# A change to a kernel

A Trainium2 kernel in raw Bass. Each change is traced through the code before it is run; then its result is given, and at the end why.

## The inputs

From the reference program:

~~~python
D_MODEL = 2048
BATCH = 1
SEQ = 512
DEPTH = 1
CHUNK = 64
N_MIXERS = 2
EPS = 1e-6
SSM_EXPAND = 2
D_INNER = SSM_EXPAND * D_MODEL
SSM_HEADDIM = 64
SSM_HEADS = D_INNER // SSM_HEADDIM
SSM_GROUPS = 8
SSM_HEADS_PER_GROUP = SSM_HEADS // SSM_GROUPS
SSM_STATE = 128
SSM_CONV = 4
SSD_CHUNK = CHUNK
CONV_DIM = D_INNER + 2 * SSM_GROUPS * SSM_STATE
SSM_IN = D_INNER + CONV_DIM + SSM_HEADS
DT_MIN = 1e-3
DT_MAX = 1e-1
POOL_EXPAND = 2
D_POOL = POOL_EXPAND * D_MODEL
POOL_WINDOWS = (2, 4, 8, 16)
POOL_GROUPS = len(POOL_WINDOWS)
POOL_GROUP_DIM = D_POOL // POOL_GROUPS
D_MIX = D_MODEL
D_RNN = D_MIX // 2
RNN_BLOCKS = 16
RNN_BLOCK = D_RNN // RNN_BLOCKS
CONV_WIDTH = 4
LRU_C = 8.0
MLA_HEADS = 8
QK_NOPE = 128
QK_ROPE = 64
V_HEAD = 128
D_ATT = MLA_HEADS * V_HEAD
Q_LORA = 512
KV_LORA = 512
ROPE_THETA = 10000.0
Q_BLOCK = 128
IN_SPLITS = (D_RNN, D_RNN, Q_LORA, KV_LORA, QK_ROPE, D_ATT)
D_IN = D_RNN + D_RNN + Q_LORA + KV_LORA + QK_ROPE + D_ATT
ADA_SCALE = 0.5
def setup_inputs(seed=0):
    out = dict(first_inputs(seed))
    for name, value in second_inputs(seed + 1).items():
        if name != "x":
            out[name + "_2"] = value
    return out
def setup_inputs(seed=0):
    import zlib
    import numpy as np
    out = dict(_drawn_inputs(seed))
    spreads = {}
    factors = {'ssm_conv_b': 5.634,
     'b_ada_2': 5.668,
     'conv_b_2': 8.0,
     'b_rg_a_2': 200.0,
     'b_rg_x_2': 64.0,
     'q_a_norm_2': 8.0,
     'w_uq_2': 3.723,
     'kv_a_norm_2': 8.0,
     'q_norm_nope_2': 8.0,
     'q_norm_rope_2': 8.0,
     'k_norm_nope_2': 8.0,
     'k_norm_rope_2': 8.0,
     'w_rg_a_2': 2.772}
    for name, (base, spread) in spreads.items():
        noise = np.random.default_rng([zlib.crc32(name.encode()), seed]).standard_normal(out[name].shape)
        drawn = base * np.exp(spread * noise) if base else spread * noise
        out[name] = __import__('jax').numpy.asarray(drawn.astype(out[name].dtype))
    for name, factor in factors.items():
        out[name] = (out[name] * factor).astype(out[name].dtype)
    return out
~~~

## The kernel

This version passes the check below. Parts that the changes do not touch are left out, as marked.

~~~python
from contextlib import ExitStack
import numpy as np
import concourse.bass as bass
from concourse import mybir
F32 = mybir.dt.float32
F32R = mybir.dt.float32r
I32 = mybir.dt.int32
ALU = mybir.AluOpType
ACT = mybir.ActivationFunctionType
AX_X = mybir.AxisListType.X
P = 128
SEQ = 512
NT = SEQ // P
D = 2048
KB = D // P
# ... lines 16 to 29 left out
UKT = 4
UCOL = 256
UNIT = UKT * UCOL
UPP = KB // UKT
PANELS = 5
GU = PANELS * UPP
KR_UNITS = KB // UKT
ADA = 3 * D
# ... lines 38 to 45 left out
RNN_BLOCKS = 8
# ... lines 47 to 56 left out
TKT, TCOL = 2, 512
# ... lines 58 to 61 left out
OUT_PANELS = D // TCOL
# ... lines 63 to 65 left out
U_RNN = U_OUT1 + OUT_PANELS * OUT1_UPP
RNN_PANELS, QKV_PANELS, GA_PANELS = 8, 4, 4
U_QKV = U_RNN + RNN_PANELS * UPP
# ... lines 69 to 72 left out
U_END = U_OUT2 + OUT_PANELS * OUT2_UPP
# ... lines 74 to 77 left out
ROUND = 1.5 * 2 ** 23
PI32 = 3.1415925
TURN = (6.28125, 2.0 ** -9 - 2.0 ** -16, 2 * np.pi - 6.28125 - 2.0 ** -9 + 2.0 ** -16)
X_BANKS = 6
X_EARLY = 5
# ... lines 83 to 89 stand in the diff
Q_BANKS, K_BANKS = (4, 2), (3, 4)
def tile_bank(g, t):
    return t % 2 if g else FIRST_BANKS[t]
def head_and_rows(k):
    return k % 2, k // 2
# ... lines 95 to 102 left out
        self.eng, self.sem, self.n, self.base = eng, sem, 0, 0
    def done(self, instruction):
        instruction.then_inc(self.sem, 1)
        self.n += 1
# ... lines 107 to 117 left out
def build_program(nc, x, ln_g, final_g, ssm_w_in, ssm_conv_w, ssm_conv_b, ssm_dt_bias, ssm_a_log, ssm_d,
# ... lines 119 to 121 left out
    ctx = ExitStack()
    with ctx:
        sem_names = {}
        def sem(name):
            assert name not in sem_names
            sem_names[name] = ctx.enter_context(nc.semaphore(name))
            return sem_names[name]
        def sb(name, shape, dt=F32, scope=ctx):
            return scope.enter_context(nc.sbuf_tensor(name, shape, dt))
        cs_rows = nc.dram_tensor("cs_rows", (HEADS, SEQ), F32).ap()
        y_rows = nc.dram_tensor("y_rows", (D_INNER, SEQ), F32).ap()
        x1_rows = nc.dram_tensor("x1_rows", (SEQ, D), F32).ap()
        ada_part = nc.dram_tensor("ada_part", (P, ADA), F32).ap()
        ps = ctx.enter_context(nc.psum_tensor("ps", [P, 8, 512], F32))
# ... lines 136 to 139 left out
        ones = sb("ones", [P, P])
# ... lines 141 to 148 left out
        scope1 = ExitStack()
# ... lines 150 to 163 left out
        scope_x = ExitStack()
        xt = sb("xt", [P, NT, D], F32, scope_x)
        xjunk = sb("xjunk", [P, D], F32, scope_x)
# ... lines 167 to 176 left out
        scope_x.close()
        scope_g = ExitStack()
# ... lines 179 to 195 left out
        gz = sb("gz", [P, GB, SEQ], F32, scope_g)
        yt = sb("yt", [P, GB, SEQ], F32, scope_g)
        scope_g.close()
        scope1.close()
# ... lines 200 to 205 stand in the diff
                   for i in range(1)]
        y_in = sb("y_in", [P, 2, 2, SEQ], F32, scope_o)
        y_parts += [[sb(f"y_{what}{i}", [P, Y_HALF, SEQ], F32R, scope_o) for what in ("hi", "lo")]
                    for i in range(1, 2)]
        x1p = sb("x1p", [P, NT, TCOL], F32, scope_o)
        scope_o.close()
        def y_block(b, low):
            return y_parts[b // Y_HALF][low][:, b % Y_HALF, :]
        scope2 = ExitStack()
        scope_r = ExitStack()
        xr = sb("xr", [P, RNN_BLOCKS, SEQ], F32, scope_r)
        scope_r.close()
        yh_hi = sb("yh_hi", [P, RNN_BLOCKS, SEQ], F32R, scope2)
        ga = sb("ga", [P, RNN_BLOCKS, SEQ], F32, scope2)
        scope_q = ExitStack()
        qkvc = sb("qkvc", [P, 2 * LORA_KB, SEQ], F32, scope_q)
        scope_q.close()
        c_lo = sb("c_lo", [P, 2 * LORA_KB, SEQ], F32R, scope2)
        scope_f = ExitStack()
        gr = sb("gr", [P, RNN_BLOCKS, SEQ], F32, scope_f)
# ... lines 226 to 231 left out
        scope_f.close()
        scope_a = ExitStack()
        c_hi = sb("c_hi", [P, 2 * LORA_KB, SEQ], F32R, scope_a)
        scope_q = ExitStack()
# ... lines 236 to 238 left out
        scope_q.close()
        yh_lo = sb("yh_lo", [P, RNN_BLOCKS, SEQ], F32R, scope_a)
        scope_q = ExitStack()
        kv_even = sb("kv_even", [P, NT, 2, NOPE + VH], F32, scope_q)
        scope_q.close()
        xo = sb("xo", [P, NT, TCOL], F32, scope_a)
        kv_odd = sb("kv_odd", [P, NT, 2, NOPE + VH], F32, scope_a)
        kv_tok = (kv_even, kv_odd)
        scope_q = ExitStack()
        pt_even = sb("pt_even", [P, NT, SEQ], F32, scope_q)
        scope_q.close()
        oo = sb("oo", [P, NT, TCOL], F32, scope_a)
# ... lines 251 to 269 left out
        scope_a.close()
        scope2.close()
        latent_sq = (gd_sq[:], gr[:, 3, :])
        def y2_block(b, low):
            if b < RNN_BLOCKS:
                return (c_hi, c_lo)[low][:, b, :]
            return (yh_hi, yh_lo)[low][:, b - RNN_BLOCKS, :]
        scope_e = ExitStack()
        x1t = sb("x1t", [P, NT, D], F32, scope_e)
# ... lines 279 to 289 stand in the diff
        ra = [ysq[:, i * P:(i + 1) * P].rearrange("p (t n) -> p t n", t=NT) for i in range(3)]
        le = [ysq[:, 3 * P + i * RNN_BLOCKS:3 * P + (i + 1) * RNN_BLOCKS] for i in range(4)]
        scope_e2.close()
        consts_made = sem("consts_made")
        rows_zeroed = sem("rows_zeroed")
# ... lines 295 to 310 left out
        unit_used = sem("unit_used")
# ... lines 312 to 359 left out
        d_bank_freed = sem("d_bank_freed")
        x1_free = sem("x1_free")
        x1_added = sem("x1_added")
        x1_squared = sem("x1_squared")
        x1g_ready = sem("x1g_ready")
        x1g_squared = sem("x1g_squared")
# ... lines 366 to 371 stand in the diff
        gateb_landed = sem("gateb_landed")
        rope_in_landed = sem("rope_in_landed")
        ada_reduced = sem("ada_reduced")
        ada_cols_ready = sem("ada_cols_ready")
        xh_ready = sem("xh_ready")
        h_turned = sem("h_turned")
# ... lines 378 to 383 left out
        f_bank_freed = sem("f_bank_freed")
# ... lines 385 to 440 left out
        def unit_ap(ring, slot, cols_=UCOL):
            return ring[:, slot, 0:UKT * cols_].rearrange("p (k n) -> p k n", k=UKT)
# ... lines 443 to 453 left out
        def _(sp):
            for t in range(NT):
                sp.dma_start(xt[:, t, :], x[0, t * P:(t + 1) * P, :]).then_inc(x_landed[t], 16)
            for h in range(2):
                at = 2 * D_INNER + h * GROUPS * P
                sp.dma_start(unit_ap(w_raw, 0)[:, :, h * P:(h + 1) * P], w_in_rows[:, 0:UKT, at:at + P]
# ... lines 460 to 470 left out
            rows(ROW_SHIFT_B, b_ada_2[0, 0:2 * D].rearrange("(b c) -> b c", c=P))
# ... lines 472 to 483 left out
            def body(g, prev, cur):
                if not cur:
                    return
                for u in range(0 if prev else 1, GU):
# ... lines 488 to 491 left out
                    src = w_in_rows[:, kq * UKT:(kq + 1) * UKT, :]
# ... lines 493 to 521 left out
            def tok_view(ring, slot, n=TCOL):
                return ring[:, slot, 0:TKT * n].rearrange("p (k n) -> p k n", k=TKT)
            w_rows = ssm_w_out[0].rearrange("(k p) n -> p k n", p=P)
            def out1_units(i, us):
                at = i * TCOL
                for u in us:
                    if i == 0 and u < RING:
                        sp.wait_ge(lo_ready, U_OUT1 + u - RING + 1)
                        for k in range(TKT):
                            sp.dma_start(tok_view(w_raw, u)[:, k, :], w_rows[:, u * TKT + k, 0:TCOL]
                                         ).then_inc(raw_landed[u], 16)
                        continue
                    load(i * OUT1_UPP + (U_OUT1 + u - RING + 1), u % RING, tok_view(w_raw, u % RING),
                         w_rows[:, u * TKT:(u + 1) * TKT, at:at + TCOL])
# ... lines 536 to 540 left out
            def load_x1(i):
                at = i * TCOL
# ... lines 543 to 545 left out
                sp.dma_start(x1p[:], x_tok[:, :, at:at + TCOL]).then_inc(x_in_landed, 16)
            def load_ada(k):
# ... lines 548 to 552 left out
                sp.dma_start(y_in[:].rearrange("p j b n -> p (j b n)"), ada_part[:, k * D:(k + 1) * D]
                             ).then_inc(ada_in_landed, 16)
# ... lines 555 to 567 left out
            sp.sem_inc(x1_free, 16)
            sp.dma_start(gateb[:], final_g.partition_broadcast(P)).then_inc(gateb_landed, 16)
            load_x1(0)
            for i in range(1, OUT_PANELS):
# ... lines 572 to 578 left out
            def load_panel(i, unit, col):
                at = col if isinstance(col, int) else sp.snap(col)
                for u in range(UPP):
                    n = unit + u - RING + 1
                    load(n if isinstance(n, int) else sp.snap(n), u % RING, unit_ap(w_raw, u % RING),
                         w2_rows[:, u * UKT:(u + 1) * UKT, bass.ds(at, UCOL)])
            load_panel(0, U_RNN, 0)
            sp.wait_ge(unit_used, U_RNN - OUT1_UPP // 2)
            sp.wait_ge(x1_free, 16 * OUT_PANELS)
# ... lines 588 to 600 stand in the diff
                load_panel(i, i * UPP + U_QKV, i * UCOL + COL_QKV)
            for u in range(KR_UNITS):
                load(U_KR + u - RING + 1, u, unit_ap(w_raw, u, ROPE),
                     w2_rows[:, u * UKT:(u + 1) * UKT, COL_KR:COL_KR + ROPE])
            with sp.Fori(0, GA_PANELS) as i:
# ... lines 606 to 608 left out
            with sp.Fori(0, PAIRS) as i:
                for u in range(4):
                    cols_, rows_ = (2 * QH, uq_rows) if u < 2 else (TCOL, ukv_rows)
# ... lines 612 to 616 left out
            def out2_units(i, us):
                fixed = isinstance(i, int)
                at = i * TCOL if fixed else sp.snap(i * TCOL)
                for u in us:
                    n = i * OUT2_UPP + (U_OUT2 + u - RING + 1)
                    load(n if fixed else sp.snap(n), u % RING, tok_view(w_raw, u % RING),
                         w_rows[:, u * TKT:(u + 1) * TKT, bass.ds(at, TCOL)])
            def out2_rest(i):
                fixed = isinstance(i, int)
                at = i * TCOL if fixed else sp.snap(i * TCOL)
                sp.wait_ge(xo_free, i if fixed else sp.snap(i))
                sp.dma_start(xo[:], x1_tok[:, :, bass.ds(at, TCOL)]).then_inc(xo_landed, 16)
                out2_units(i, range(RING, OUT2_UPP))
            out2_units(0, range(OUT2_UPP))
            sp.wait_ge(unit_used, U_OUT2 + 1)
            sp.dma_start(xo[:], x1_tok[:, :, 0:TCOL]).then_inc(xo_landed, 16)
            out2_units(1, range(RING))
            with sp.Fori(1, OUT_PANELS - 1) as i:
                out2_rest(i)
                out2_units(i + 1, range(RING))
            out2_rest(OUT_PANELS - 1)
        @block.gpsimd
        def _(pool):
# ... lines 640 to 642 left out
            st.done(nc.gpsimd.memset(ones[:], 1.0))
# ... lines 644 to 646 left out
            st.done(nc.gpsimd.affine_select(out=tri[:], in_=ones[:], compare_op=ALU.is_ge, fill=0.0,
                                            base=0, pattern=[[1, P]], channel_multiplier=-1))
            st.done(nc.gpsimd.affine_select(out=halves[:], in_=ones[0:2, :], compare_op=ALU.is_ge, fill=0.0,
# ... lines 650 to 656 left out
            pool.sem_inc(consts_made, 1)
# ... lines 658 to 668 left out
            pool.sem_inc(yt_free, 1)
            def body(g, prev, cur):
# ... lines 671 to 683 left out
                if cur:
                    pool.wait_ge(ada_used, g * KB + KB)
                    pool.dma_start(columns(ada_part, g * ADA_COLS, ADA_COLS), ada_acc[:]).then_inc(ada_stored, 16)
                if prev:
# ... lines 688 to 690 left out
                    pool.sem_inc(yt_free, 1)
            walk(pool, body)
            pool.wait_ge(h_lo_ready, KB)
            pool.wait_ge(x1_free, 16 * (OUT_PANELS + 1))
            st.done(nc.gpsimd.memset(wblk[:], 0.0))
            st.wait()
            pool.sem_inc(gates_free, 1)
            def load_gates(j):
                pool.wait_ge(gates_free, j + 1)
                for kind, w in enumerate((w_rg_a_2, w_rg_x_2)):
# ... lines 701 to 704 left out
            for k, gain in enumerate((q_norm_nope_2, k_norm_nope_2)):
# ... lines 706 to 708 left out
            with pool.Fori(0, RNN_BLOCKS) as j:
                load_gates(j)
            pool.wait_ge(unit_used, U_PAIR)
            pool.wait_ge(rnn_done, RNN_BLOCKS)
# ... lines 713 to 718 left out
            for k, (table, half) in enumerate(((0, 0), (1, 1), (1, 0), (0, 1))):
# ... lines 720 to 740 left out
        def _(act):
# ... lines 742 to 758 left out
            def hi(g, u):
# ... lines 760 to 764 left out
                if not fixed or g or u >= RING:
                    act.wait_ge(unit_used, g * GU + u - RING + 1)
                nc.scalar.activation(w_hi[:, s, :], w_raw[:, s, :], ACT.Copy).then_inc(hi_ready, 1)
# ... lines 768 to 779 left out
            def dt_hi():
                act.wait_ge(dt_landed, 16 * 4)
                nc.scalar.activation(dt_w[:, :, 0, :], dt_raw[:], ACT.Copy).then_inc(dt_w_ready, 1)
# ... lines 783 to 790 left out
            def take_raw(g, j):
                act.wait_ge(unit_used, g * GU + (j + 1) * UPP)
# ... lines 793 to 820 left out
            def z_tanh(g, j):
                act.wait_ge(conv_done, g * 3 + 2 + j)
                act.wait_ge(unit_used, g * GU + (4 + j) * UPP)
# ... lines 824 to 876 left out
            def split_hi(unit, slot, landed):
                act.wait_ge(raw_landed[slot], landed * 16)
                act.wait_ge(unit_used, unit - RING + 1)
                nc.scalar.activation(w_hi[:, slot, :], w_raw[:, slot, :], ACT.Copy).then_inc(hi_ready, 1)
# ... lines 881 to 883 left out
            def y_hi(j):
                for b in (2 * j, 2 * j + 1):
                    if b % 2 == 0:
                        act.wait_ge(y_in_landed[j % 2], 16 * (j // 2 + 1))
                    if b == 0:
                        act.wait_ge(unit_used, U_OUT1 - UPP + 1)
                    if b == 2:
                        act.wait_ge(unit_used, U_OUT1)
                    nc.scalar.activation(y_block(b, 0), y_in[:, j % 2, b % 2, :], ACT.Copy,
# ... lines 893 to 904 left out
            def x1_squares(i):
# ... lines 906 to 914 left out
                act.dma_start(x1_tok[:, :, i * TCOL:(i + 1) * TCOL], x1p[:]).then_inc(x1_free, 16)
# ... lines 916 to 920 left out
            def x1_last_squares():
                i = OUT_PANELS - 1
# ... lines 923 to 936 left out
            x1_squares(0)
            for i in range(1, OUT_PANELS):
                last = i == OUT_PANELS - 1
                for u in range(RING, OUT1_UPP + RING - 2 * last):
# ... lines 941 to 946 stand in the diff
                nc.scalar.activation(r, r, ACT.Sqrt).then_inc(root_done, 1)
            act.wait_ge(x1_rms_ready, 1)
            for t in (2, 3):
                nc.scalar.activation(xh[:, t, 0:TCOL], x1t[:, t, 0:TCOL], ACT.Copy, scale=x1rr[:, t:t + 1]
                                     ).then_inc(xh_half_ready, 1)
            act.wait_ge(ada_cols_ready, 2)
            def modulate(kb):
                act.wait_ge(h_turned, kb + 1)
                if kb >= 4:
                    act.wait_ge(h_lo_ready, kb - 3)
# ... lines 957 to 962 stand in the diff
            make_h_hi(0)
            modulate(1)
            for kb in range(1, KB):
                if kb + 1 < KB:
                    modulate(kb + 1)
                make_h_hi(kb)
                if kb in (3, 7):
                    u = (kb + 1) // UKT + 1
                    split_hi(U_RNN + u, u, landed_before(U_RNN) + 1)
            act.wait_ge(h_turned, KB)
            act.wait_ge(xh_ready, NT * OUT_PANELS - 2)
            for u in range(UPP):
                if u == UPP - 1:
                    for n in range(2):
                        if n:
                            act.wait_ge(unit_used, U_RNN + UPP)
                        else:
                            act.wait_ge(f_bank_done, 1)
                        nc.scalar.activation(xr[:, n, :], ps[:, n, :], ACT.Copy).then_inc(f_bank_freed, 1)
                split_hi(U_RNN + RING + u, u, landed_before(U_RNN) + 2)
# ... lines 983 to 989 left out
            def kr_hi(u):
                act.wait_ge(raw_landed[u], (landed_before(U_KR) + 1) * 16)
                act.wait_ge(unit_used, U_KR + u - RING + 1)
                nc.scalar.activation(unit_ap(w_hi, u, 2 * ROPE)[:, :, 0:ROPE], unit_ap(w_raw, u, ROPE), ACT.Copy
                                     ).then_inc(hi_ready, 1)
            def make_c_hi(b):
                at = b + ROW_QA
                nc.scalar.activation(c_hi[:, bass.ds(b, 1), :].rearrange("p o n -> p (o n)"),
                                     qkvc[:, bass.ds(b, 1), :].rearrange("p o n -> p (o n)"), ACT.Copy,
                                     scale=cols[:, bass.ds(at, 1)]).then_inc(c_hi_ready, 1)
            def panels(part, unit, count, dst, lru=None, first=0):
                with act.Fori(first, count) as i:
                    for u in range(UPP):
                        if part == 3 and not first and u == 1:
                            act.wait_ge(latent_added, 2)
                            make_c_hi(i)
                        if u == UPP - 1:
                            act.wait_ge(f_bank_done, i + (part * 4 + 1))
                            nc.scalar.activation(dst[:, bass.ds(i * 2, 1), :], ps[:, 0:1, :], ACT.Copy
                                                 ).then_inc(f_bank_freed, 1)
                            act.wait_ge(unit_used, i * UPP + (unit + UPP))
                            nc.scalar.activation(dst[:, bass.ds(i * 2 + 1, 1), :], ps[:, 1:2, :], ACT.Copy
                                                 ).then_inc(f_bank_freed, 1)
                            if lru is not None:
                                act.wait_ge(var_ready, i + (lru + 1))
                                nc.scalar.activation(lt[4][:], lt[4][:], ACT.Sqrt).then_inc(dev_ready, 1)
                        if part == 2 and first:
# ... lines 1017 to 1019 left out
                        if part == 3 and first and u == 0:
                            act.wait_ge(rnn_done, RNN_BLOCKS - 1)
                            for b in range(LORA_KB - 1, 2 * LORA_KB - 1):
                                make_c_hi(b)
                        if lru is None:
# ... lines 1025 to 1037 left out
            panels(0, U_RNN, 4, xr, first=1)
            panels(1, U_RNN + 16, 4, gr)
            panels(2, U_QKV, 3, qkvc, 0)
            panels(2, U_QKV, 4, qkvc, 0, first=3)
            for u in range(RING):
                split_hi(U_GA + u, u, landed_before(U_GA) + 1)
                if u in (0, 2):
                    part = u // 2
                    if part:
                        act.wait_ge(latent_added, part)
                    else:
                        act.wait_ge(rnn_done, NT)
                        act.wait_ge(f_bank_freed, 2 * (RNN_PANELS + QKV_PANELS + 1))
                    nc.scalar.activation(gr[:, 0:LORA_KB, :], qkvc[:, part * LORA_KB:(part + 1) * LORA_KB, :], ACT.Square
# ... lines 1052 to 1056 left out
            act.wait_ge(rnn_done, RNN_BLOCKS)
# ... lines 1058 to 1060 left out
            def read_tile(g, t):
# ... lines 1062 to 1064 left out
                else:
                    act.wait_ge(unit_used, U_PAIR + g * 4 + t // 4 * 2 + 2)
                if t < 4:
# ... lines 1068 to 1071 left out
                    nc.scalar.activation(q_tok[:, t, :, :].rearrange("p h n -> p (h n)"), acc, ACT.Copy,
# ... lines 1073 to 1075 left out
                else:
                    r = rskv[:, t - 4:t - 3]
                    nc.scalar.activation(kv_tok[g % 2][:, t - 4, :, :].rearrange("p h n -> p (h n)"),
                                         ps[:, bank, :], ACT.Copy, scale=r)
# ... lines 1080 to 1083 left out
            def make_y2_hi(b):
                src = xr[:, b, :] if b < RNN_BLOCKS else ga[:, b - RNN_BLOCKS, :]
                if b >= RNN_BLOCKS:
                    act.wait_ge(head_read, b - RNN_BLOCKS + 1)
                    act.wait_ge(y2_lo_ready, b - RNN_BLOCKS + 1)
                nc.scalar.activation(y2_block(b, 0), src, ACT.Copy).then_inc(y2_hi_ready, 1)
            def turned(g):
# ... lines 1091 to 1110 left out
                nc.scalar.activation(qpt[:], ps[:, qpe_bank(g), :], ACT.Copy).then_inc(qk_ready, 1)
# ... lines 1112 to 1155 left out
            nc.scalar.activation(mask_r[:], maskn[:], ACT.Copy).then_inc(mask_ready, 1)
# ... lines 1157 to 1166 left out
            def out2_panel(i, last, first=0):
# ... lines 1168 to 1171 left out
                if last:
                    for t in range(NT):
                        act.wait_ge(o_ready, i + t + 1)
                        act.dma_start(out_tok[:, t, i * TCOL:(i + 1) * TCOL], oo[:, t, :]).then_inc(out_stored, 16)
                    return
                act.wait_ge(o_ready, i + 1)
                act.dma_start(out_tok[:, :, bass.ds(i * TCOL, TCOL)], oo[:]).then_inc(out_stored, 16)
# ... lines 1179 to 1182 left out
            act.wait_ge(out_stored, 16 * (OUT_PANELS + NT))
        @block.vector
        def _(dve):
# ... lines 1186 to 1219 left out
            def lo(g, u):
                s = u % RING
                dve.wait_ge(hi_ready, g * GU + u + 1)
                nc.vector.tensor_tensor(w_lo[:, s, :], w_raw[:, s, :], w_hi[:, s, :].bitcast(F32),
                                        ALU.subtract).then_inc(lo_ready, 1)
# ... lines 1225 to 1392 left out
            def body(g, prev, cur):
# ... lines 1394 to 1397 left out
                for u in range(GU):
# ... lines 1399 to 1414 left out
                    if prev and u == 0:
                        if not cur:
                            dve.wait_ge(z_acc_freed, 2 * GROUPS - 1)
                            dve.sem_inc(d_bank_freed, NT)
# ... lines 1419 to 1450 left out
            def split_lo(unit, slot):
                dve.wait_ge(hi_ready, unit + 1)
                nc.vector.tensor_tensor(w_lo[:, slot, :], w_raw[:, slot, :], w_hi[:, slot, :].bitcast(F32),
                                        ALU.subtract).then_inc(lo_ready, 1)
            def out1_lo(i, u):
                split_lo(i * OUT1_UPP + (U_OUT1 + u), u % RING)
            def y_lo(j):
                for b in (2 * j, 2 * j + 1):
                    dve.wait_ge(y_hi_ready, b + 1)
                    nc.vector.scalar_tensor_tensor(y_block(b, 1), y_in[:, j % 2, b % 2, :],
                                                   cols[:, ROW_NORM + b:ROW_NORM + b + 1],
                                                   y_block(b, 0).bitcast(F32), ALU.mult, ALU.subtract
# ... lines 1463 to 1482 left out
            def x1_panel(i):
                dve.wait_ge(x_in_landed, i * 16 + 16)
                for t in range(NT):
                    if t < NT - 1:
                        dve.wait_ge(d_bank_done, i * (NT - 1) + t + 1)
                    else:
                        dve.wait_ge(unit_used, i * OUT1_UPP + (U_OUT1 + OUT1_UPP))
# ... lines 1490 to 1492 left out
                    dve.sem_inc(d_bank_freed, 1)
                    if i == OUT_PANELS - 1:
                        if t == 0:
                            dve.wait_ge(unit_used, U_RNN - OUT1_UPP // 2)
                        nc.vector.tensor_tensor(xh[:, t, LAST_X1:], x1p[:, t, :], gateb[:, LAST_X1:], ALU.mult
                                                ).then_inc(x1g_ready, 1)
            def x1_gain(i):
                if i == 0:
                    dve.wait_ge(gateb_landed, 16)
                for t in range(NT):
                    dve.wait_ge(x1_squared, i * NT + (t + 1))
                    nc.vector.tensor_tensor(x1p[:, t, :], x1p[:, t, :], gateb[:, i * TCOL:(i + 1) * TCOL], ALU.mult
                                            ).then_inc(x1g_ready, 1)
            def x1_sum(i):
                dve.wait_ge(x1g_squared, i * NT + NT)
                for k, s_ in enumerate((x1ss, x1gs)):
                    part = x1_part[:, k, :]
                    if i == 0:
                        ins = nc.vector.tensor_copy(s_, part)
                    else:
                        ins = nc.vector.tensor_tensor(s_, s_, part, ALU.add)
# ... lines 1514 to 1520 left out
            def ada_cols(k):
                dve.wait_ge(ada_reduced, k + 1)
                col = (shc, scc)[k]
                at = (ROW_SHIFT_B, ROW_SCALE_B)[k]
                nc.vector.scalar_tensor_tensor(col, ps[:, 7, k * KB:(k + 1) * KB], float(k), cols[:, at:at + KB], ALU.add, ALU.add
                                               ).then_inc(ada_cols_ready, 1)
            for i in range(1, OUT_PANELS):
                dve.wait_ge(x1_summed, i)
                for u in range(RING, OUT1_UPP + RING):
# ... lines 1530 to 1535 stand in the diff
                    out1_lo(i, u)
# ... lines 1537 to 1543 stand in the diff
            st.done(nc.vector.tensor_scalar(x1rr, x1ss, EPS / D, EPS * EPS, ALU.mult, ALU.add))
            st.done(mean_eps(x1rs, x1ss, D))
            dve.wait_ge(x1g_squared, NT * OUT_PANELS)
# ... lines 1547 to 1556 stand in the diff
                if c == OUT_PANELS - 1 and t == 0:
                    dve.wait_ge(x1_free, 16 * (OUT_PANELS + 1))
                src = x1t[:, t, at] if c < OUT_PANELS - 1 else xh[:, t, at]
# ... lines 1560 to 1573 stand in the diff
                if kb in (UKT, 2 * UKT):
# ... lines 1575 to 1585 stand in the diff
                st.done(nc.vector.tensor_copy(lconst[:, k, :], cols[:, ROW_CONV2_W + 8 * k:ROW_CONV2_W + 8 * k + 8]))
            st.done(nc.vector.tensor_copy(lconst[:, 4, :], cols[:, ROW_CONV2_B:ROW_CONV2_B + 8]))
            for k, at in ((5, ROW_RG_A), (6, ROW_RG_X)):
                st.done(nc.vector.tensor_scalar(lconst[:, k, :], cols[:, at:at + 8], 0.5, None, ALU.mult))
            lam = cols[:, ROW_LRU:ROW_LRU + 8]
# ... lines 1591 to 1623 left out
            for part in TURN:
                st.wait()
                st.done(nc.vector.scalar_tensor_tensor(ra[0][:], ra[1][:], -part, ra[0][:], ALU.mult, ALU.add))
# ... lines 1627 to 1636 left out
            def kr_lo(u):
                dve.wait_ge(hi_ready, U_KR + u + 1)
                w = unit_ap(w_hi, u, 2 * ROPE)
                nc.vector.tensor_tensor(w[:, :, ROPE:], unit_ap(w_raw, u, ROPE), w[:, :, 0:ROPE].bitcast(F32),
                                        ALU.subtract).then_inc(lo_ready, 1)
            def make_c_lo(b):
# ... lines 1643 to 1645 left out
                nc.vector.scalar_tensor_tensor(c, src, cols[:, bass.ds(at, 1)], hi_.bitcast(F32),
                                               ALU.mult, ALU.subtract).then_inc(c_lo_ready, 1)
            def panels(unit, count, lru=None, first=0, conv=True, late=None):
                steps = LRU_STEPS - (0 if conv else CONV_STEPS) + (0 if late is None else LATE_STEPS)
                with dve.Fori(first, count) as i:
                    if lru is not None:
# ... lines 1652 to 1656 left out
                    for u in range(UPP):
                        if unit == U_QKV and first and u == 3:
                            kr_lo(u)
                        if lru is not None and u == 3:
                            lru_tail(xb, gb, n)
                        if lru is not None and conv and u == 0:
# ... lines 1663 to 1672 left out
                        if late is not None and u == 2:
                            late()
                        if lru is not None and u == 1:
                            lru_logs(gb, n)
                if lru is not None:
# ... lines 1678 to 1690 left out
            def lru_logs(gb, n):
# ... lines 1692 to 1698 left out
                nc.vector.scalar_tensor_tensor(lt[4][:], lt[1][:], 2.0, lt[3][:], ALU.mult, ALU.subtract
# ... lines 1700 to 1710 left out
                nc.vector.tensor_tensor(lt[4][:], lt[4][:], lt[5][:], ALU.subtract).then_inc(var_ready, 1)
# ... lines 1712 to 1722 left out
            for u in range(RING):
# ... lines 1724 to 1726 left out
                if u in (1, 3):
                    part = u // 2
                    dve.wait_ge(latent_squared, part + 1)
# ... lines 1730 to 1733 left out
            dve.wait_ge(unit_used, U_GA)
            nc.vector.tensor_copy(ysq[:], ps[:, 2, :]).then_inc(kr_taken, 1)
            def kr_sums():
# ... lines 1737 to 1751 left out
                dve.sem_inc(root_asked, 1)
# ... lines 1753 to 1787 left out
            def k_sums(g):
# ... lines 1789 to 1795 left out
                dve.sem_inc(root_asked, 1)
# ... lines 1797 to 1926 left out
            dve.sem_inc(z_bank_freed, NT)
            for b in range(KB - 2, KB):
                make_y2_lo(b)
            dve.sem_inc(out_stored, 16)
            def out2_panel(i, last, first=0):
                for u in range(first, OUT2_UPP):
                    if u == OUT2_UPP - 1:
                        dve.wait_ge(xo_landed, i * 16 + 16)
                        dve.wait_ge(out_stored, i * 16 + 16)
                        for t in range(NT):
                            if t < NT - 1:
                                dve.wait_ge(z_bank_done, i * (NT - 1) + t + 1)
                            else:
                                dve.wait_ge(unit_used, i * OUT2_UPP + (U_OUT2 + OUT2_UPP))
# ... lines 1941 to 1947 left out
                        if not last:
                            dve.wait_ge(o_ready, i + 1)
                            dve.sem_inc(xo_free, 1)
# ... lines 1951 to 1957 left out
        def _(pe):
# ... lines 1959 to 1969 left out
            def keep_running(turns):
                for _ in range(turns):
                    nc.tensor.transpose(ps[:, 1, 0:P], ident[:], ident[:])
# ... lines 1973 to 2025 left out
            def project(g, u):
# ... lines 2027 to 2041 left out
                for n in range(2):
                    for k in range(UKT):
                        kb = kq * UKT + k
# ... lines 2045 to 2049 left out
                        if first and p == 0 and n == 0 and kb < 2 * UKT - X_EARLY:
                            turn_block(X_EARLY + kb)
                mm.then_inc(unit_used, 1)
# ... lines 2053 to 2081 left out
            def body(g, prev, cur):
                gp = g - 1
                for u in range(GU):
# ... lines 2085 to 2088 left out
                    if not prev and u < 2:
                        for kb in range((u + 2) * UKT, (u + 3) * UKT):
# ... lines 2091 to 2107 left out
            def tok_unit(unit_wait, slot, n, lhs, kb0, first, last, freed=None, done=None):
                pe.wait_ge(lo_ready, unit_wait)
                for t in range(NT):
                    if first and freed is not None:
# ... lines 2112 to 2117 left out
                    if last and done is not None and t < NT - 1:
                        mm.then_inc(done, 1)
                mm.then_inc(unit_used, 1)
            def blocks(tensors):
                return [lambda b, a=a: a[:, b, :] for a in tensors]
            def out1_unit(i, u):
                pe.wait_ge(y_lo_ready, (u + 1) * TKT)
                tok_unit(i * OUT1_UPP + (U_OUT1 + u + 1), u % RING, TCOL,
                         [lambda b: y_block(b, 0), lambda b: y_block(b, 1)], u * TKT,
                         u == 0, u == OUT1_UPP - 1,
                         lambda t: pe.wait_ge(d_bank_freed, i * NT + t + 1), d_bank_done)
            walk(pe, body)
            for u in range(len(LAST_SCAN), OUT1_UPP):
                if u == Y_HALF // TKT + 3:
                    pe.wait_ge(y_squared, 2)
                    for t in range(NT):
                        mm = nc.tensor.matmul(ps[:, 4, t:t + 1], ysq[:, t * P:(t + 1) * P], ones[:, 0:1],
                                              start=True, stop=True)
                    mm.then_inc(ysq_summed, 1)
                out1_unit(0, u)
            def ada_piece(k):
                pe.wait_ge(ada_in_landed, 16 * (k + 1))
                for b in range(KB):
# ... lines 2141 to 2148 stand in the diff
                    nc.tensor.transpose(ps[:, 6, 0:P], ident[:], ident[:])
            for i in range(1, OUT_PANELS):
                for u in range(OUT1_UPP):
                    out1_unit(i, u)
# ... lines 2153 to 2159 stand in the diff
                if kb == 0:
                    pe.wait_ge(xh_half_ready, 2)
                if kb >= 4:
                    pe.wait_ge(h_lo_ready, kb - 3)
# ... lines 2164 to 2167 left out
            def first_panel(u):
                pe.wait_ge(lo_ready, U_RNN + u + 1)
                for n in range(2):
                    if u == 0:
                        pe.wait_ge(f_bank_freed, n + 1)
                    for k in range(UKT):
                        kb = u * UKT + k
# ... lines 2175 to 2178 left out
                        if n == 0 and kb + UKT < KB:
                            turn_x1(kb + UKT)
                    if n == 0 and u == UPP - 1:
                        mm.then_inc(f_bank_done, 1)
                mm.then_inc(unit_used, 1)
            for kb in range(UKT):
# ... lines 2185 to 2196 stand in the diff
                        pe.wait_ge(lo_ready, i * UPP + (unit + u + 1))
                        for n in range(2):
                            if u == 0:
                                pe.wait_ge(f_bank_freed, i * 2 + (part * 8 + n + 1))
                            for k in range(UKT):
                                kb = u * UKT + k
# ... lines 2203 to 2207 left out
                        mm.then_inc(unit_used, 1)
                        if lru is not None and u == 1:
# ... lines 2210 to 2216 left out
            panels(0, U_RNN, 4, first=1)
            panels(1, U_RNN + 16, 4)
            panels(2, U_QKV, 4, 0)
            for u in range(KR_UNITS):
                pe.wait_ge(lo_ready, U_KR + u + 1)
                for k in range(UKT):
                    kb = u * UKT + k
# ... lines 2224 to 2229 left out
                mm.then_inc(unit_used, 1)
# ... lines 2231 to 2235 left out
            def sum_latents():
                for part in range(2):
                    pe.wait_ge(latent_added, part + 1)
                    for t in range(NT):
                        mm = nc.tensor.matmul(ps[:, 6, part * NT + t:part * NT + t + 1],
                                              latent_sq[part][:, t * P:(t + 1) * P], ones[:, 0:1], start=True, stop=True)
# ... lines 2242 to 2246 left out
            def turn_kpe():
# ... lines 2248 to 2253 left out
                pe.sem_inc(pe_turned, 1)
            def tile(g, t):
# ... lines 2256 to 2262 left out
                elif t == 1:
                    pe.wait_ge(gates_free, RNN_BLOCKS + 1)
                elif t == 4:
                    pe.wait_ge(f_bank_freed, 34)
                    pe.wait_ge(latent_rms_ready, 1)
                n = 2 * QH if q else TCOL
# ... lines 2269 to 2277 left out
                else:
                    mm.then_inc(unit_used, 2)
            def score(p, j):
# ... lines 2281 to 2286 left out
                for h, bank in enumerate(banks):
# ... lines 2288 to 2291 left out
                for h, bank in enumerate(banks):
# ... lines 2293 to 2315 left out
            def turn_q_tok(g):
# ... lines 2317 to 2319 left out
                for h, bank in enumerate(Q_BANKS):
# ... lines 2321 to 2341 left out
            def out2_tiles(count):
                for _ in range(count):
# ... lines 2344 to 2354 left out
                    if t == NT - 1:
                        mm.then_inc(unit_used, 1)
# ... lines 2357 to 2458 left out
~~~

## The check

Each version is built for the chip and then run in the instruction-level simulator with its race detector on. The run must end, and the outputs must be finite and agree with the reference within bounds. A version can fail by a data race, a semaphore race, a deadlock, NaN or inf, wrong values, a read of memory that it has not written, or a refusal by the build. The simulator fills memory that was never written with NaN and refuses most reads of bytes that still belong to an earlier tile.

## Change 1, to the kernel above

~~~diff
--- before.py
+++ after.py
@@ -83,7 +83,7 @@
 LAST_SCAN = (1, 2, 4, 5, 7, 8, 10, 11, 13)
 ADA_AT = 6
 LAST_X1 = (OUT_PANELS - 1) * TCOL
-GATE_BANKS = (2, 3, 6, 7)
+GATE_BANKS = (0, 1, 2, 3)
 Z_BANK = (2, 6)
 ADA_SLOTS = (*range(1, 14), 15, 18, 19)
 FIRST_BANKS = (2, 4, 3, 5, 0, 1, 6, 7)
@@ -200,6 +200,9 @@
         gateb = sb("gateb", [P, D])
         rope_t = sb("rope_t", [P, 2, NT, ROPE // 2])
         lconst = sb("lconst", [P, 8, RNN_BLOCKS])
+        scope_w = ExitStack()
+        ones_r = sb("ones_r", [P, P], F32R, scope_w)
+        scope_w.close()
         kr_tok = sb("kr_tok", [P, NT, ROPE])
         scope_o = ExitStack()
         y_parts = [[sb(f"y_{what}{i}", [P, Y_HALF, SEQ], F32R, scope_o) for what in ("hi", "lo")]
@@ -279,11 +282,14 @@
         xh = sb("xh", [P, NT, D], F32, scope_e)
         scope_e.close()
         scope_e2 = ExitStack()
-        sb("under_gate", [P, RNN_BLOCKS * SEQ], F32, scope_e2)
+        sb("under_gate", [P, 9 * D], F32, scope_e2)
         gate_in = sb("gate_in", [P, D], F32, scope_e2)
-        sb("under_h_mod", [P, 2 * NT * D + 2 * KB * SEQ - RNN_BLOCKS * SEQ - D], F32, scope_e2)
+        gate_hi = sb("gate_hi", [P, D], F32R, scope_e2)
+        gate_lo = sb("gate_lo", [P, D], F32R, scope_e2)
+        sb("under_h_mod", [P, 2 * NT * D + 2 * KB * SEQ - 12 * D], F32, scope_e2)
         h_mod = sb("h_mod", [P, 4, SEQ], F32, scope_e2)
-        sb("under_x1p", [P, NT * TCOL], F32, scope_e2)
+        gate_kept = sb("gate_kept", [P, 2, 512], F32, scope_e2)
+        sb("under_x1p", [P, NT * TCOL - D // 2], F32, scope_e2)
         rt_i = sb("rt_i", [P, NT], I32, scope_e2)
         rt_f = sb("rt_f", [P, NT], F32, scope_e2)
         invf = sb("invf", [P, ROPE // 2], F32, scope_e2)
@@ -366,6 +372,7 @@
         x1_summed = sem("x1_summed")
         x1t_landed = sem("x1t_landed")
         ada_in_landed = sem("ada_in_landed")
+        gate_split = sem("gate_split")
         gate_summed = sem("gate_summed")
         x1_rms_ready = sem("x1_rms_ready")
         xh_half_ready = sem("xh_half_ready")
@@ -588,13 +595,13 @@
             for t in range(NT):
                 sp.dma_start(x1t[:, t, 0:D - TCOL], x1_rows[t * P:(t + 1) * P, 0:D - TCOL]
                              ).then_inc(x1t_landed, 16)
+            sp.wait_ge(unit_used, U_RNN - 6)
+            sp.dma_start(gate_in[:], ada_part[:, 2 * D:]).then_inc(ada_in_landed, 16)
             sp.dma_start(rt_i[:], positions_2[0].rearrange("(t p) -> p t", p=P),
                          allow_slow_non_contiguous=True).then_inc(rope_in_landed, 16)
             sp.dma_start(invf[:], inv_freq.partition_broadcast(P)).then_inc(rope_in_landed, 16)
             sp.wait_ge(x1g_ready, NT * OUT_PANELS)
             sp.dma_start(gateb[:], b_ada_2[0, 2 * D:].partition_broadcast(P)).then_inc(gateb_landed, 16)
-            sp.wait_ge(xh_ready, NT * OUT_PANELS - 2)
-            sp.dma_start(gate_in[:], ada_part[:, 2 * D:]).then_inc(ada_in_landed, 16)
             with sp.Fori(1, RNN_PANELS) as i:
                 load_panel(i, i * UPP + U_RNN, i * UCOL)
             with sp.Fori(0, QKV_PANELS) as i:
@@ -941,6 +948,10 @@
                     out1_hi(i, u)
                 if not last:
                     x1_squares(i)
+            act.wait_ge(ada_in_landed, 16 * 3)
+            act.wait_ge(unit_used, U_RNN - 4)
+            nc.scalar.activation(ones_r[:], ones[:], ACT.Copy)
+            nc.scalar.activation(gate_hi[:], gate_in[:], ACT.Copy).then_inc(gate_split, 1)
             x1_last_squares()
             act.wait_ge(root_asked, 2)
             for r in (x1rr, x1rs):
@@ -957,6 +968,8 @@
                 nc.scalar.activation(h_mod[:, kb % 4, :], ps[:, 4 + kb % 4, :], ACT.Identity,
                                      bias=shc[:, kb:kb + 1], scale=scc[:, kb:kb + 1]).then_inc(h_mod_ready, 1)
             def make_h_hi(kb):
+                if kb == UKT:
+                    act.wait_ge(gate_summed, 1)
                 act.wait_ge(h_mod_ready, kb + 1)
                 nc.scalar.activation(h_hi[:, kb, :], h_mod[:, kb % 4, :], ACT.Copy).then_inc(h_hi_ready, 1)
             modulate(0)
@@ -1530,6 +1543,11 @@
                     if i == 1 and u == RING + ADA_AT + 2:
                         ada_cols(0)
                     if u == OUT1_UPP + RING - (2 if i == OUT_PANELS - 1 else 1):
+                        if i == OUT_PANELS - 1:
+                            dve.wait_ge(gate_split, 1)
+                            dve.wait_ge(unit_used, U_RNN - 2)
+                            nc.vector.tensor_tensor(gate_lo[:], gate_in[:], gate_hi[:].bitcast(F32), ALU.subtract
+                                                    ).then_inc(gate_split, 1)
                         x1_panel(i)
                         if i == OUT_PANELS - 1:
                             break
@@ -1537,7 +1555,6 @@
                 if i < OUT_PANELS - 1:
                     x1_gain(i)
                     x1_sum(i)
-            dve.sem_inc(f_bank_freed, 2)
             dve.wait_ge(x1_squared, NT * OUT_PANELS)
             st.done(nc.vector.tensor_tensor(x1ss, x1ss, x1_part[:, 0, :], ALU.add))
             st.wait()
@@ -1547,10 +1564,10 @@
             st.done(nc.vector.tensor_tensor(x1gs, x1gs, x1_part[:, 1, :], ALU.add))
             st.wait()
             nc.vector.scalar_tensor_tensor(x1rr, x1gs, 1.0 / D, x1rr, ALU.mult, ALU.add).then_inc(root_asked, 1)
-            ada_cols(1)
             dve.wait_ge(root_done, NT + 2)
             dve.wait_ge(x1t_landed, 16 * NT)
             nc.vector.reciprocal(x1rr, x1rr).then_inc(x1_rms_ready, 1)
+            ada_cols(1)
             dve.wait_ge(x1_rms_ready, 1)
             def scale_x1(c, t):
                 at = slice(c * TCOL, (c + 1) * TCOL)
@@ -1560,14 +1577,20 @@
                 nc.vector.tensor_scalar(xh[:, t, at], src, x1rr[:, t:t + 1], None, ALU.mult).then_inc(xh_ready, 1)
             for t in range(2):
                 scale_x1(0, t)
-            for t in range(NT):
+            dve.wait_ge(gate_summed, 1)
+            for n in range(2):
+                nc.vector.tensor_copy(gate_kept[:, n, :], ps[:, GATE_BANKS[n], :]).then_inc(f_bank_freed, 1)
+            for t in range(2):
                 scale_x1(1, t)
             for kb in range(KB):
                 if kb == 4:
                     dve.wait_ge(root_done, NT + 3)
                     st.done(nc.vector.reciprocal(x1rs, x1rs))
-                if kb < KB - 8:
-                    scale_x1(kb // 4 + 2, kb % 4)
+                if kb == 1:
+                    for t in range(2, NT):
+                        scale_x1(1, t)
+                if 1 <= kb <= KB - 8:
+                    scale_x1((kb - 1) // 4 + 2, (kb - 1) % 4)
                 dve.wait_ge(h_hi_ready, kb + 1)
                 nc.vector.tensor_tensor(h_lo[:, kb, :], h_mod[:, kb % 4, :], h_hi[:, kb, :].bitcast(F32),
                                         ALU.subtract).then_inc(h_lo_ready, 1)
@@ -1575,11 +1598,12 @@
                     split_lo(U_RNN + kb // UKT + 1, kb // UKT + 1)
             for u in range(UPP):
                 split_lo(U_RNN + RING + u, u)
-            dve.wait_ge(gate_summed, 1)
+            dve.wait_ge(f_bank_freed, 2)
             dve.wait_ge(gateb_landed, 32)
             for j, b in enumerate(GATE_BANKS):
                 at = slice(j * 512, (j + 1) * 512)
-                st.done(nc.vector.tensor_tensor(gateb[:, at], gateb[:, at], ps[:, b, :], ALU.add))
+                st.done(nc.vector.tensor_tensor(gateb[:, at], gateb[:, at],
+                                                gate_kept[:, j, :] if j < 2 else ps[:, b, :], ALU.add))
             st.wait()
             dve.sem_inc(gate_summed, 1)
             for k in range(TAPS):
@@ -2141,8 +2165,6 @@
                     mm = nc.tensor.matmul(ps[:, 7, k * KB + b:k * KB + b + 1],
                                           y_in[:, b // 8, b // 4 % 2, b % 4 * P:(b % 4 + 1) * P], ones[:, 0:1],
                                           start=True, stop=True)
-                    if k and b % 2:
-                        keep_running(1)
                 mm.then_inc(ada_reduced, 1)
             def keep_running(turns):
                 for _ in range(turns):
@@ -2153,7 +2175,14 @@
                     if i == 1 and u == ADA_AT:
                         ada_piece(0)
             ada_piece(1)
-            keep_running(12)
+            pe.wait_ge(gate_split, 2)
+            pe.wait_ge(d_bank_freed, NT * (OUT_PANELS + 1))
+            for j, b in enumerate(GATE_BANKS):
+                for part in (gate_hi, gate_lo):
+                    mm = nc.tensor.matmul(ps[:, b, :], ones_r[:], part[:, j * 512:(j + 1) * 512],
+                                          start=part is gate_hi, stop=part is gate_lo)
+            mm.then_inc(gate_summed, 1)
+            keep_running(4)
             pe.wait_ge(ada_cols_ready, 2)
             def turn_x1(kb):
                 pe.wait_ge(xh_ready, kb // 4 * NT + 2)
@@ -2185,12 +2214,7 @@
                 turn_x1(kb)
             for u in range(UPP):
                 first_panel(u)
-            pe.wait_ge(ada_in_landed, 16 * 3)
             pe.wait_ge(h_lo_ready, KB)
-            pe.wait_ge(d_bank_freed, NT * (OUT_PANELS + 1))
-            for j, b in enumerate(GATE_BANKS):
-                mm = nc.tensor.matmul(ps[:, b, :], ones[:], gate_in[:, j * 512:(j + 1) * 512], start=True, stop=True)
-            mm.then_inc(gate_summed, 1)
             def panels(part, unit, count, lru=None, first=0):
                 with pe.Fori(first, count) as i:
                     for u in range(UPP):
~~~

### Trace

1. Hunks, in order.
- GATE_BANKS goes from (2,3,6,7) to (0,1,2,3).
- `ones_r` (F32R) is laid under `kr_tok`.
- `gate_in` moves to float offset 9*D. `gate_hi`, `gate_lo` and `gate_kept` are new.
- New semaphore `gate_split`.
- SP: the `gate_in` DMA now follows `unit_used >= U_RNN - 6`; the `xh_ready` wait goes.
- ACT makes `ones_r` and `gate_hi`, and waits on `gate_summed` at kb 4.
- DVE makes `gate_lo` and copies banks 0 and 1, raising `f_bank_freed`. The `xh` scaling order and the place of `ada_cols(1)` change.
- PE: the gate matmul moves ahead of the first panel, as a hi/lo pair; filler transposes are cut.

2. Layout. The old scope_e2 prefix was 8*512 + D + (8D + 8D - 8*512 - D) = 16D. The new one is 9D + 3D + (16D - 12D) = 16D, so `h_mod` stays. Afterwards D/2 + (D - D/2) = D, so `rt_i` stays. `ones_r` takes 128 floats under `kr_tok`'s NT*ROPE = 256, so no space grows.

3. Which live bytes lie under `gate_in`, `gate_hi` and `gate_lo`? Several declarations are left out. If scope_o starts at the same base with Y_HALF = 16, then y_hi0 is 0..4D, y_lo0 4D..8D, `y_in` 8D..9D, y_hi1 9D..13D, y_lo1 13D..17D and `x1p` 17D..18D. The names `under_h_mod` and `under_x1p` fit that. The new tiles are then y blocks 16-19, 20-23 and 24-27.

4. Are those blocks spent? An out1 unit takes TKT = 2 blocks and a panel 16 units. `U_RNN - 6` means 10 units of the last panel are done, so blocks 0-19. `U_RNN - 4` gives 0-23, and `U_RNN - 2` gives 0-27. PE completes matmuls in program order. Each overwrite is covered exactly.

5. `h_hi` blocks 4-15 seem to cover the three gate tiles, as `if kb == UKT: act.wait_ge(gate_summed, 1)` suggests. PE raises that count only after `gate_split >= 2` and the matmuls, so the split and its readers are over before kb 4.

6. Operands: `ones_r` and both parts are F32R, the moving width is 512 and the output is one bank. Start is on hi and stop on lo, one group per bank. `ones_r` has no increment of its own; the next ACT instruction carries `gate_split`. The Trainium skill describes the ScalarE queue as strict FIFO, but that does not itself state write-completion order, so a small doubt stays.

7. PSUM banks 0-3: PE waits `d_bank_freed >= 20`, that is NT initially plus 4 per panel over four panels, so `x1_panel(3)` has finished reading. The later `keep_running` writes bank 6 and the turns use banks 4-7. `first_panel` needs `f_bank_freed` 1 for bank 0 and 2 for bank 1, which the two DVE copies raise in that order. Banks 2 and 3 stay untouched by `first_panel` until the final DVE add.

8. Can the scaling order starve PE? `xh_ready` is 2 after c=0 and 4 after c=1, t=0,1. At kb 1 it reaches 6, then 7; at kb 4, 10; at kb 8, 14. `turn_x1` needs 2 for kb 0-3, 6 for 4-7, 10 for 8-11 and 14 for 12-15. DVE at kb 1 does the scaling before waiting on h_hi 2, which depends on turns 0-2 only. At kb 4 it reaches 10 before waiting on h_hi 5. At kb 8 it reaches 14 needing only turn 8. No circle.

9. Can the gate chain lock? ACT waits for the third `ada_in_landed` before `x1_last_squares`. SP before that DMA needs `x1_free` 64: 16 by hand plus the stores of panels 0-2, all earlier on ACT. `load_panel(0, ...)` needs lo up to U_RNN, and DVE makes lo through u = 17 before it stops at u = 18 for `gate_lo`. PE can therefore finish out1. DVE's `ada_cols(1)` needs `ada_reduced` 2, which PE reaches before its gate wait. The chain runs.

10. `gate_kept` lies on tokens 0-1 of `x1p` if step 3 holds. Does the last store of x1 still read them? `x1_last_squares` is left out. The wait for `x1_free` 80 stands before `scale_x1` overwrites `xh` in place at c=3, which hints that the last store reads `xh`. If it reads `x1p`, the copy would race. The pool's `wblk` address is also left out. Neither point can be decided.

11. Shared count `ada_in_landed`: three DMAs raise it by 16: `load_ada(0)`, `load_ada(1)` and `gate_in`. PE's `ada_piece(1)` waits for `16 * (k + 1)` = 32, after all the out1 units. Is `gate_in` ordered after that wait? Formerly SP waited `xh_ready >= 14`. DVE's scaling came after `ada_cols(1)`, which waited for `ada_reduced` 2, and PE raised that after its wait for 32. That wait is removed.

12. Now SP needs `unit_used >= U_RNN - 6`, reached six units before PE gets to `ada_piece(1)`. Nothing in that condition includes the landing of `load_ada(1)`: the printed waits on `ada_in_landed` are PE's 16 and 32 and ACT's 48, and the 32 comes after the out1 loop. So `load_ada(1)` and `gate_in` may both be in flight with PE's wait still ahead.

13. Does one SP queue order them? The Trainium skill's DMA page says completion is not FIFO per issuing engine, and that two DMAs in flight on one semaphore can let a wait pass before the earlier one has landed. 16 from `load_ada(0)` plus 16 from `gate_in` meets 32 while `y_in` is still being filled. ACT's wait for 48 takes the sum and is sound. An SP wait in the left-out loop lines could close this; none is printed.

14. Weighing: tile reuse, banks, counts and the new order hold on the printed lines. The fault found is the wait for 32, which `gate_in`'s increment can satisfy in place of `load_ada(1)`'s, because the removed `xh_ready` wait was the ordering. The forecast is a semaphore race. The undecided `gate_kept` overlay ranks second, as a possible data race.

Verdict before the run: it fails with a semaphore race (chance of passing: 36 in 100).

### Result

The version passed the check. It also gave the right result on a Trainium2 chip.

## Why change 1 passed

A near version failed with a data race:

~~~text
RaceCondition: Single-core race (core 0)
READ(xh) without proper synchronization with prior op WRITE(xh) which is DVE instruction #1464, but this READ is only synchronized with DVE instructions through #1463.
Prior Instruction I-4064 : DVE TensorScalarPtr out=[dt.float32@xh_set+6656:[[8192, 128], [1, 512]]] in=[dt.float32@x1t_set+6656:[[8192, 128], [1, 512]], dt.float32@small_set+63:[[64, 128], [1, 1]]] op0=AluOpType.mult reverse0=False op1=AluOpType.bypass reverse1=False apply_transpose=False is_tensor_scalar_addr=False is_scalar_tensor_tensor=False is_tensor_tensor_scan=False negate_second_output=False  update:S[xh_ready]++1
[cut]
~~~

From that version to this one:

~~~diff
--- before.py
+++ after.py
@@ -1584,12 +1584,12 @@
                 scale_x1(1, t)
             for kb in range(KB):
+                if kb == 4:
+                    dve.wait_ge(root_done, NT + 3)
+                    st.done(nc.vector.reciprocal(x1rs, x1rs))
                 if kb == 1:
                     for t in range(2, NT):
                         scale_x1(1, t)
-                if kb == 4:
-                    dve.wait_ge(root_done, NT + 3)
-                    st.done(nc.vector.reciprocal(x1rs, x1rs))
-                if kb < KB - 8:
-                    scale_x1(kb // 4 + 2, kb % 4)
+                if 1 <= kb <= KB - 8:
+                    scale_x1((kb - 1) // 4 + 2, (kb - 1) % 4)
                 dve.wait_ge(h_hi_ready, kb + 1)
                 nc.vector.tensor_tensor(h_lo[:, kb, :], h_mod[:, kb % 4, :], h_hi[:, kb, :].bitcast(F32),
~~~

The easiest place to break is the shared count `xh_ready`. PE's `turn_x1(kb)` waits for `kb // 4 * NT + 2`, so `turn_x1(4)` waits for 6. That count must mean all four `scale_x1(1, t)` are done.

In this version `t = 0, 1` of column 1 bring it to 4. At `kb == 1` the loop `for t in range(2, NT)` brings it to 5 and 6, and only then does `if 1 <= kb <= KB - 8` scale column 2, giving 7. Later counts of 10 and 14 likewise close columns 2 and 3.

The near version ran `if kb < KB - 8: scale_x1(kb // 4 + 2, kb % 4)` already at kb 0. Count 5 was then column 2, and 6 was `scale_x1(1, 2)`, with `scale_x1(1, 3)` only 7. The message's write at `xh_set+6656` is 3 * 2048 + 512, which is t = 3 of column 1. A READ synchronized only through #1463 missed #1464; the reader is likely the transpose in `turn_x1(4)`.

The rule comes from the code and the message: a count proves only the increments issued up to it. The moved order, now `(kb - 1) // 4 + 2`, keeps that true.

The trace in hindsight. Steps 11 to 13 went wrong as a verdict: they took "Nothing in that condition includes the landing of `load_ada(1)`" as settled. The skill page does say DMAs on one queue need not complete in order, so the suspicion was fair. The run reports no race on `ada_in_landed`; whether an unseen wait or the checker's view of the queue closes it cannot be told, and the simulator pass and one correct chip run do not prove that order on a chip.

Step 8 recounted `xh_ready` correctly, "At kb 1 it reaches 6, then 7", but asked only whether PE could starve. It never asked which writes the first six increments stand for. The printed `kb // 4 * NT + 2` beside `for t in range(2, NT)` placed before `scale_x1((kb - 1) // 4 + 2, (kb - 1) % 4)` showed that they include all four column 1 writes that `turn_x1(4)` reads.

The second suspicion, `gate_kept` over `x1p` in step 10, was reported by no run.

To carry over. When a change reorders instructions that raise one semaphore, list which write each count stands for and check that every wait's number covers all the writes its reader needs, besides checking that the number is reached.
